# A change to a kernel

A Trainium2 kernel in Tile for eight cores. Each change is traced through the code before it is run; then its result is given, and at the end why.

## The inputs

From the reference program:

~~~python
D_MODEL = 1024
BATCH = 1
SEQ = 1024
DEPTH = 1
EPS = 1e-6
POOL_WINDOWS = (2, 4, 8, 16)
N_POOL_GROUPS = len(POOL_WINDOWS)
POOL_WIDTH = D_MODEL // 2
POOL_GC = POOL_WIDTH // N_POOL_GROUPS
HEAD_DIM = 64
N_Q_HEADS = (D_MODEL // 2) // HEAD_DIM
N_KV_HEADS = 2
GROUP = N_Q_HEADS // N_KV_HEADS
ATTN_WIDTH = N_Q_HEADS * HEAD_DIM
KV_WIDTH = N_KV_HEADS * HEAD_DIM
WINDOW = 128
BLOCK = 128
NEG_INF = -1e30
ROPE_THETA = 500000.0
ROT_DIM = HEAD_DIM // 4
N_BRANCHES = 2
GATE_WIDTH = N_BRANCHES * D_MODEL
IN_SPLITS = (POOL_WIDTH, POOL_WIDTH + ATTN_WIDTH, POOL_WIDTH + ATTN_WIDTH + KV_WIDTH,
             POOL_WIDTH + ATTN_WIDTH + 2 * KV_WIDTH)
IN_WIDTH = POOL_WIDTH + ATTN_WIDTH + 2 * KV_WIDTH + GATE_WIDTH
D_FF = 4 * D_MODEL
kernel_name = "hybrid_pool_swa_sink_gated_block"
_drawn_inputs = setup_float32
def setup_float32(seed: int = 0) -> dict:
    key = jax.random.key(0)
    ks = jax.random.split(key, 16)
    nrm = jax.random.normal
    f32 = jnp.float32
    def gain(k):
        return 1.0 + 0.1 * nrm(k, (DEPTH, D_MODEL), f32)
    return {
        "x": nrm(ks[0], (BATCH, SEQ, D_MODEL), f32),
        "g_mix_pre": gain(ks[1]),
        "w_in": nrm(ks[2], (DEPTH, D_MODEL, IN_WIDTH), f32) * D_MODEL ** -0.5,
        "b_in": 0.02 * nrm(ks[3], (DEPTH, IN_WIDTH), f32),
        "w_pool": nrm(ks[4], (DEPTH, N_POOL_GROUPS, POOL_GC, POOL_GC), f32) * POOL_GC ** -0.5,
        "pool_scale": 1.0 + 0.1 * nrm(ks[5], (DEPTH, POOL_WIDTH), f32),
        "attn_sinks": 0.5 * nrm(ks[6], (DEPTH, N_Q_HEADS), f32),
        "w_branch_pool": nrm(ks[7], (DEPTH, POOL_WIDTH, D_MODEL), f32) * POOL_WIDTH ** -0.5,
        "w_branch_attn": nrm(ks[8], (DEPTH, ATTN_WIDTH, D_MODEL), f32) * ATTN_WIDTH ** -0.5,
        "w_out": nrm(ks[9], (DEPTH, D_MODEL, D_MODEL), f32) * D_MODEL ** -0.5,
        "g_mix_post": gain(ks[10]),
        "g_mlp_pre": gain(ks[11]),
        "w_up": nrm(ks[12], (DEPTH, D_MODEL, D_FF), f32) * D_MODEL ** -0.5,
        "w_down": nrm(ks[13], (DEPTH, D_FF, D_MODEL), f32) * D_FF ** -0.5,
        "g_mlp_post": gain(ks[14]),
    }
def setup_float32(seed=0):
    import zlib
    import numpy as np
    out = dict(_drawn_inputs(seed))
    spreads = {}
    factors = {'b_in': 3.3, 'attn_sinks': 8.0}
    for name, (base, spread) in spreads.items():
        noise = np.random.default_rng([zlib.crc32(name.encode()), seed]).standard_normal(out[name].shape)
        drawn = base * np.exp(spread * noise) if base else spread * noise
        out[name] = __import__('jax').numpy.asarray(drawn.astype(out[name].dtype))
    for name, factor in factors.items():
        out[name] = (out[name] * factor).astype(out[name].dtype)
    return out
def setup_inputs():
    return {k: jnp.asarray(v).astype(jnp.bfloat16) for k, v in setup_float32(0).items()}
~~~

## The kernel

This version passes the check below.

~~~python
import numpy as np
import ml_dtypes
from concourse import mybir
import concourse.bass as bass
from concourse.libnrt import logical_to_physical_core_id, get_dma_mask_from_physical, PhysicalAddress
BF = mybir.dt.bfloat16
F32 = mybir.dt.float32
ALU = mybir.AluOpType
ACTF = mybir.ActivationFunctionType
D = 1024
EPS = 1e-6
NEG = -1e30
def input_shard_spec():
    return {
        "x": (None, ("core_a", "core_b", "hbm"), None),
        "w_pool": (None, "hbm", None, None),
        "pool_scale": (None, "hbm"),
        "attn_sinks": (None, "hbm"),
        "w_branch_pool": (None, None, "hbm"),
        "w_branch_attn": (None, None, "hbm"),
        "w_out": (None, "hbm", None),
        "w_up": (None, None, "hbm"),
        "w_down": (None, "hbm", None),
    }
def _tables():
    pos = np.arange(1024, dtype=np.float32)
    inv = np.float32(500000.0) ** (-np.arange(0, 16, 2, dtype=np.float32) / np.float32(16))
    ang = pos[:, None] * inv[None, :].astype(np.float32)
    c, s = np.cos(ang), np.sin(ang)
    rows = np.concatenate([c, c, -s, s], axis=1).astype(np.float32).reshape(8, 128, 32)
    rope = np.zeros((8, 128, 64), dtype=np.float32)
    q = np.arange(128)[:, None]
    k = np.arange(128)[None, :]
    tab = np.zeros((8, 128, 960), dtype=np.float32)
    src = np.arange(128)
    for core in range(8):
        tab[core, :, 128:256] = np.where(k <= q, 0.0, NEG)
        for who in range(2):
            blk = core ^ who
            rope[core, :, who * 32:who * 32 + 32] = rows[blk]
            tab[core, :, who * 256:who * 256 + 128] = np.where((k > q) & (blk > 0), 0.0, NEG)
            for g in range(2):
                w = (2, 4, 8, 16)[2 * (core % 2) + g]
                t = blk * 128 + np.arange(128)
                cnt = np.minimum(t + 1, w).astype(np.float32)
                so = blk * 128 + src
                own = ((so[:, None] <= t[None, :]) & (so[:, None] > t[None, :] - w)) / cnt[None, :]
                own = own - np.eye(128)
                sp = so - 128
                prev = ((sp[:, None] > t[None, :] - w) & (sp[:, None] >= 0)) / cnt[None, :]
                o = 384 + (who * 2 + g) * 128
                tab[core, :, o:o + 128] = own
                o = 896 + (who * 2 + g) * 16
                tab[core, :, o:o + 16] = prev[:, 0:16]
    return rope, tab.astype(ml_dtypes.bfloat16)
def _peer(arm, rank):
    lg = arm.logical - arm.logical % 8 + rank
    ph = logical_to_physical_core_id(lg, arm.node_id_4 & 1, trn_type="TRN2")
    pa = PhysicalAddress.from_phys(ph)
    return pa, get_dma_mask_from_physical(arm.pa.phys, ph)
def _first8(mask):
    bits = [e for e in range(16) if mask >> e & 1][-8:]
    return sum(1 << e for e in bits)
def kernel(tc, ins, outs):
    nc = tc.nc
    out = outs[0]
    G = [list(range(8))]
    POOL, SP, PE = mybir.EngineType.Pool, mybir.EngineType.SP, mybir.EngineType.PE
    ACT, DVE = mybir.EngineType.Activation, mybir.EngineType.DVE
    rope_np, tab_np = _tables()
    rope_d = nc.inline_tensor(rope_np, name="rope_tab")
    tab_d = nc.inline_tensor(tab_np, name="core_tab")
    id_d = nc.inline_tensor(np.eye(128).astype(ml_dtypes.bfloat16), name="ident_tab")
    with (
        tc.tile_pool(name="w", bufs=1) as wp,
        tc.tile_pool(name="a", bufs=1) as ap,
        tc.tile_pool(name="ps", bufs=8, space=bass.MemoryType.PSUM) as psp,
    ):
        def bank(dt=F32):
            n = 512 if dt == F32 else 1024
            return psp.tile([128, n], dt, name="bank", tag="bank")
        def T(name, shape, dt=BF):
            return ap.tile(shape, dt, name=name)
        def W(name, shape, dt=BF, tag=None):
            return wp.tile(shape, dt, name=name, tag=tag or name)
        issued = []
        def after(d, name, reason):
            tc.add_manual_dep(d.ins, name, mybir.DependencyInfo(mybir.DependencyClass.Sync, mybir.DependencyReason.DATA), reason=reason)
        def load(dst, src, depth=3, behind=None):
            d = nc.sync.dma_start(out=dst, in_=src)
            if len(issued) >= depth:
                after(d, issued[-depth].ins.name, "pace")
            if behind is not None:
                after(d, behind.ins.name, "behind")
            issued.append(d)
        xs = T("xs", [128, D])
        ident = T("ident", [128, 128])
        grow = T("grow", [8, 128])
        load(xs[:], ins["x"][0, :, :], depth=9)
        load(grow[:], ins["g_mix_pre"][0].rearrange("(k p) -> k p", p=128), depth=9)
        load(ident[:], id_d[:, :], depth=9)
        warm0 = T("warm0", [128, 512])
        nc.vector.memset(warm0[:], 0.0)
        one = T("one", [128, 1], F32)
        nc.vector.memset(one[:], 1.0)
        warm = T("warm", [128, 1], F32)
        nc.scalar.activation(warm[:], one[:], ACTF.Sqrt)
        win = ins["w_in"][0].rearrange("(k p) c -> p k c", p=128)
        wkvf = W("wkvf", [128, 8, 2, 2, 64], tag="wkvf")
        load(wkvf[:].rearrange("p k t h d -> p k (t h d)"), win[:, :, 1024:1280], depth=9)
        pid = nc.sync.partition_id()
        hb = pid % 2
        wq = W("wq", [128, 8, 256])
        wkv = W("wkv", [128, 8, 128])
        brow = T("brow", [128, 640])
        e0 = T("e0", [128, 128])
        nc.vector.memset(brow[:], 0.0)
        nc.vector.memset(e0[:], 0.0)
        nc.vector.memset(e0[0:1, :], 1.0)
        bin1 = ins["b_in"]
        load(wq[:], win[:, :, bass.ds(hb * 256 + 512, 256)], depth=9)
        load(brow[0:1, 512:640].rearrange("a (t d) -> a t d", t=2), bin1[0:1, 1024:1280].rearrange("a (t h d) -> a t h d", t=2, h=2)[:, :, bass.ds(hb, 1), :].rearrange("a t h d -> a t (h d)"), depth=9)
        load(brow[0:1, 0:512].rearrange("a (t d) -> a t d", t=2), bin1[0:1, 0:1024].rearrange("a (t h d) -> a t h d", t=2, h=2)[:, :, bass.ds(hb, 1), :].rearrange("a t h d -> a t (h d)"), depth=9)
        wu = W("wu", [128, 8, 256], tag="wu")
        load(wu[:], win[:, :, bass.ds(hb * 256, 256)], depth=9)
        rope = T("rope", [128, 2, 32], F32)
        load(rope[:].rearrange("p a b -> p (a b)"), rope_d[:][bass.ds(pid, 1), :, :].rearrange("a p c -> p (a c)"), depth=9)
        gpid = nc.gpsimd.partition_id()
        ghb = gpid % 2
        big = T("big", [128, 2, 704])
        prevh = T("prevh", [128, 2, 448])
        hT = T("hT", [128, 2, 8, 128])
        yp = T("yp", [128, 2, 2, 128])
        ypr = T("ypr", [128, 2, 2, 128])
        ya = T("ya", [128, 2, 2, 128])
        yar = T("yar", [128, 2, 2, 128])
        mpart = T("mpart", [128, D])
        mrecv = T("mrecv", [128, D])
        x2T = T("x2T", [128, 2, 8, 128])
        frecv = [T(f"frecv{i}", [128, 512]) for i in range(2)]
        every = [T(f"every{i}", [128, 7, 512]) for i in range(2)]
        tho = T("tho", [128, 2, 8, 128])
        with (
            tc.collective(
                replica_groups=G,
                shared_outs=[prevh[:], hT[:, 1], ypr[:], yar[:], mrecv[:], x2T[:, 1], frecv[0][:], frecv[1][:], every[0][:], every[1][:]],
                sems=16,
            ) as cc,
            tc.manual_schedule(engines={PE, ACT, DVE, POOL, SP}),
        ):
            def send(arm, rank, dst, src, sem, mask_of=lambda m: m):
                pa, m = _peer(arm, rank)
                cc.remote_dma(dst, src, remote_sem=cc.sems[sem], pid=pa.pnc, routing_id=pa.rid, dma_engine_mask=mask_of(m))
            def pair_exchange(dst, src, sem):
                for arm in tc.SwitchCoreId([POOL], n=256):
                    send(arm, (arm.logical % 8) ^ 1, dst, src, sem)
                cc.wait_inc(cc.sems[sem], 16, acquire=[dst])
            def keep_warm(n, wb=None):
                wb = wb or bank()
                for _ in range(n):
                    nc.tensor.matmul(wb[:], lhsT=warm0[:, 0:128], rhs=warm0[:], start=True, stop=True)
            keep_warm(5)
            xh = T("xh", [128, D])
            junk = xh
            ss0 = T("ss0", [128, 2], F32)
            r0 = T("r0", [128, 1], F32)
            nc.scalar.activation(junk[:, 0:512], xs[:, 0:512], ACTF.Square, scale=1.0 / 32, accum_out=ss0[:, 0:1])
            nc.vector.scalar_tensor_tensor(junk[:, 512:1024], xs[:, 512:1024], 1.0 / D, xs[:, 512:1024], op0=ALU.mult, op1=ALU.mult, accum_out=ss0[:, 1:2])
            nc.vector.tensor_scalar(ss0[:, 1:2], ss0[:, 1:2], EPS, None, op0=ALU.add)
            nc.scalar.activation(r0[:], ss0[:, 0:1], ACTF.Sqrt, bias=ss0[:, 1:2])
            gb = bank(BF)
            nc.tensor.transpose(gb[:, 0:8], grow[:], ident[0:8, 0:8])
            gT = T("gT", [128, 8], F32)
            nc.vector.tensor_copy(gT[:], gb[:, 0:8])
            keep_warm(3)
            dr0 = T("dr0", [128, 128])
            nc.vector.reciprocal(r0[:], r0[:])
            nc.vector.tensor_scalar(dr0[:], ident[:], r0[:], None, op0=ALU.mult)
            vhb = nc.vector.partition_id() % 2
            nc.vector.tensor_copy(
                wkv[:].rearrange("p k (t d) -> p k t d", t=2),
                wkvf[:, :, :, bass.ds(vhb, 1), :].rearrange("p k t h d -> p k t (h d)"))
            for q4 in range(4):
                tb = bank()
                for k in range(2):
                    kk = q4 * 2 + k
                    nc.tensor.matmul(tb[:, k * 128:(k + 1) * 128], lhsT=xs[:, kk * 128:(kk + 1) * 128], rhs=dr0[:], start=True, stop=True)
                if q4 % 2 == 0:
                    hlast = nc.vector.tensor_tensor(
                        hT[:, 0, 2 * q4:2 * q4 + 2, :], tb[:, 0:256].rearrange("p (k r) -> p k r", k=2),
                        gT[:, 2 * q4:2 * q4 + 2].unsqueeze(2).to_broadcast([128, 2, 128]), op=ALU.mult)
                else:
                    for k in range(2):
                        kk = q4 * 2 + k
                        hlast = nc.scalar.activation(hT[:, 0, kk, :], tb[:, k * 128:(k + 1) * 128], ACTF.Copy, scale=gT[:, kk:kk + 1])
            keep_warm(3)
            nc.scalar.activation(warm[:], one[:], ACTF.Exp)
            pair_exchange(hT[:, 1], hT[:, 0], 0)
            sink = T("sink", [128, 4])
            vecs = T("vecs", [16, 128])
            nc.gpsimd.memset(vecs[:], 0.0)
            brows = bin1[0].rearrange("(k p) -> k p", p=128)
            for t in range(2):
                nc.gpsimd.dma_start(out=vecs[8 + 4 * t:12 + 4 * t, :], in_=brows[bass.ds(ghb * 4 + 10 + 8 * t, 4), :])
            nc.gpsimd.dma_start(out=vecs[0:2, :], in_=ins["pool_scale"][0].rearrange("(k p) -> k p", p=128))
            nc.gpsimd.dma_start(out=sink[:], in_=ins["attn_sinks"][0].partition_broadcast(128))
            wg = W("wg", [128, 8, 2, 512], tag="wg")
            tab = T("tab", [128, 960])
            def load_wg(t, i, behind=None):
                load(wg[:, :, t, 256 * i:256 * i + 256], win[:, :, bass.ds(hb * 512 + 1280 + 1024 * t + 256 * i, 256)], behind=behind)
            load_wg(0, 0, hlast)
            load(tab[:], tab_d[:][bass.ds(pid, 1), :, :].rearrange("a p c -> p (a c)"))
            load_wg(0, 1)
            load_wg(1, 0)
            wpool = W("wpool", [128, 2, 128])
            wbp = W("wbp", [128, 4, 512], tag="wbp")
            wba = W("wba", [128, 4, 512], tag="wba")
            wo = W("wo", [128, 4, 1024])
            gpost = T("gpost", [128, D])
            gmlp = T("gmlp", [128, D])
            wup = [W(f"wup{i}", [128, 8, 256]) for i in range(8)]
            wdn = [W(f"wdn{i}", [128, 2, 1024]) for i in range(8)]
            gfin = T("gfin", [128, 512])
            def load_up(i, behind=None):
                load(wup[i][:], ins["w_up"][0].rearrange("(k p) c -> p k c", p=128)[:, :, 256 * i:256 * i + 256], behind=behind)
            def load_dn(i, behind=None):
                load(wdn[i][:], ins["w_down"][0].rearrange("(k p) c -> p k c", p=128)[:, 2 * i:2 * i + 2, :], behind=behind)
            band_o = tab[:, 384:896].rearrange("p (w g r) -> p w g r", w=2, g=2)
            band_p = tab[:, 896:960].rearrange("p (w g r) -> p w g r", w=2, g=2)
            qn = T("qn", [128, 2, 6, 64])
            bb = T("bb", [128, 640])
            def proj(who):
                A, B = bank(), bank()
                for b, w, cn, o in ((A, wkv, 128, 256), (A, wq, 256, 0), (B, wu, 256, 0)):
                    for k in range(8):
                        nc.tensor.matmul(b[:, o:o + cn], lhsT=hT[:, who, k, :], rhs=w[:, k, :], start=(k == 0), stop=(k == 7))
                    if who == 0 and w is wq:
                        for o2, c0, cn2 in ((0, 256, 384), (384, 0, 256)):
                            b2 = bank()
                            nc.tensor.matmul(b2[:, 0:cn2], lhsT=e0[:], rhs=brow[:, c0:c0 + cn2], start=True, stop=True)
                            nc.scalar.copy(bb[:, o2:o2 + cn2], b2[:, 0:cn2])
                qkv = T(f"qkv{who}", [128, 384], F32)
                nc.vector.tensor_tensor(qkv[:], A[:, 0:384], bb[:, 0:384], op=ALU.add)
                src = qkv[:, 0:320].rearrange("p (h d) -> p h d", h=5)
                C16 = rope[:, who, 0:16].unsqueeze(1)
                S16 = rope[:, who, 16:32].unsqueeze(1)
                ta = T(f"ra{who}", [128, 5, 16], F32)
                tb_ = T(f"rb{who}", [128, 5, 16], F32)
                nc.scalar.copy(qn[:, who, 0:5, 16:64], src[:, :, 16:64])
                nc.scalar.copy(big[:, who, 384:448], qkv[:, 320:384])
                nc.vector.tensor_tensor(ta[:], src[:, :, 0:16], C16.to_broadcast([128, 5, 16]), op=ALU.mult)
                nc.vector.tensor_tensor(tb_[:, :, 0:8], src[:, :, 8:16], S16[:, :, 0:8].to_broadcast([128, 5, 8]), op=ALU.mult)
                nc.vector.tensor_tensor(tb_[:, :, 8:16], src[:, :, 0:8], S16[:, :, 8:16].to_broadcast([128, 5, 8]), op=ALU.mult)
                nc.vector.tensor_tensor(qn[:, who, 0:5, 0:16], ta[:], tb_[:], op=ALU.add)
                nc.vector.tensor_copy(qn[:, who, 5, :], qn[:, who, 4, :])
                nc.vector.tensor_tensor(big[:, who, 448:704], B[:, 0:256], bb[:, 384:640], op=ALU.add)
            def qk_transpose(who):
                tb = bank(BF)
                for c in range(3):
                    nc.tensor.transpose(tb[:, c * 128:(c + 1) * 128], qn[:, who, 2 * c:2 * c + 2, :].rearrange("p h d -> p (h d)"), ident[:])
                return nc.vector.tensor_copy(big[:, who, 0:384], tb[:, 0:384])
            vt = T("vt", [128, 16], F32)
            pscT = vt[:, 0:2]
            bgh = T("bgh", [128, 8], F32)
            def gates(who, t, es=range(4), b=None):
                b = b or bank()
                for e in es:
                    for k in range(8):
                        nc.tensor.matmul(b[:, e * 128:(e + 1) * 128], lhsT=wg[:, k, t, e * 128:(e + 1) * 128], rhs=hT[:, who, k, :], start=(k == 0), stop=(k == 7))
                return b
            def tanh(who, t, b):
                for e in range(4):
                    nc.scalar.activation(tho[:, who, t * 4 + e, :], b[:, e * 128:(e + 1) * 128], ACTF.Tanh, bias=bgh[:, t * 4 + e:t * 4 + e + 1], scale=0.5)
            proj(0)
            proj(1)
            svs = {}
            def masks(who):
                for j in range(2):
                    sv = bank()[:].rearrange("p (h k) -> p h k", h=2)
                    nc.tensor.matmul(sv, lhsT=ident[:], rhs=tab[:, who * 128:who * 128 + 256].unsqueeze(1).to_broadcast([128, 2, 256]), start=True, stop=False)
                    svs[who, j] = sv
            qk_transpose(0)
            masks(0)
            klast = qk_transpose(1)
            masks(1)
            vb = bank(BF)
            nc.tensor.transpose(vb[:, 0:16], vecs[:], ident[0:16, 0:16])
            nc.vector.tensor_copy(vt[:], vb[:, 0:16])
            nc.vector.tensor_scalar(bgh[:], vb[:, 8:16], 0.5, None, op0=ALU.mult)
            nsink = T("nsink", [128, 4], F32)
            nc.vector.tensor_scalar(nsink[:], sink[:], -1.0, None, op0=ALU.mult)
            for arm in tc.SwitchCoreId([POOL], n=256):
                r = arm.logical % 8
                near, far = (1, 0) if r % 2 == 0 else (0, 1)
                send(arm, (r + 2) % 8, prevh[:, far], big[:, 1 - far, 256:704], 1, _first8)
                send(arm, r, prevh[:, near], big[:, 1 - near, 256:704], 1)
            cc.wait_inc(cc.sems[1], 24, acquire=[prevh[:]])
            load_wg(1, 1, klast)
            load(wpool[:], ins["w_pool"][0].rearrange("g c d -> c g d"))
            for t, nm in ((wbp, "w_branch_pool"), (wba, "w_branch_attn")):
                src = ins[nm][0].rearrange("(k p) c -> p k c", p=128)
                load(t[:, 0:2, :], src[:, bass.ds(hb * 2, 2), :])
                load(t[:, 2:4, :], src[:, bass.ds(2 - hb * 2, 2), :])
            load(gpost[:], ins["g_mix_post"][0].partition_broadcast(128))
            load(gmlp[:], ins["g_mlp_pre"][0].partition_broadcast(128))
            tanh(0, 0, gates(0, 0))
            P = T("P", [128, 2, 4, 256])
            pT = T("pT", [128, 2, 4, 2, 128])
            diag = T("diag", [128, 2, 4, 128])
            mx = T("mx", [128, 8], F32)
            negm = T("negm", [128, 8], F32)
            den = T("den", [128, 8], F32)
            esk = T("esk", [128, 8], F32)
            rec = T("rec", [128, 8], F32)
            OWN = (128, 0)
            db = bank()
            dbv = db[:].rearrange("p (w g r) -> p w g r", w=2, g=2)
            dT = T("dT", [128, 2, 2, 128])
            def score(who, j):
                sv = svs[who, j]
                o, p_ = OWN[who], 128 - OWN[who]
                for i in range(2):
                    q = big[j * 64:j * 64 + 64, who, i * 128:i * 128 + 128]
                    nc.tensor.matmul(sv[:, i, o:o + 128], lhsT=q, rhs=big[j * 64:j * 64 + 64, who, 256:384], start=False, stop=False)
                    nc.tensor.matmul(sv[:, i, p_:p_ + 128], lhsT=q, rhs=prevh[j * 64:j * 64 + 64, who, 0:128], start=False, stop=(i == 1))
                hs = slice(who * 4 + j, who * 4 + j + 3, 2)
                nc.vector.tensor_reduce(mx[:, hs], sv, mybir.AxisListType.X, ALU.max)
                nc.vector.scalar_tensor_tensor(negm[:, hs], mx[:, hs], -0.125, nsink[:, j:j + 3:2], op0=ALU.mult, op1=ALU.min)
                for i in range(2):
                    h = 2 * i + j
                    w4 = who * 4 + h
                    nc.scalar.activation(P[:, who, h, :], sv[:, i, :], ACTF.Exp, bias=negm[:, w4:w4 + 1], scale=0.125, accum_out=den[:, w4:w4 + 1])
            def sink_term(who):
                hs = slice(4 * who, 4 * who + 4)
                nc.vector.tensor_tensor(esk[:, hs], negm[:, hs], nsink[:], op=ALU.subtract)
                nc.scalar.activation(esk[:, hs], esk[:, hs], ACTF.Exp)
            def normaliser(who):
                hs = slice(4 * who, 4 * who + 4)
                nc.vector.tensor_tensor(den[:, hs], den[:, hs], esk[:, hs], op=ALU.add)
                nc.vector.reciprocal(rec[:, hs], den[:, hs])
                nc.vector.tensor_tensor(
                    diag[:, who], ident[:].unsqueeze(1).to_broadcast([128, 4, 128]),
                    rec[:, hs].unsqueeze(2).to_broadcast([128, 4, 128]), op=ALU.mult)
            score(0, 0)
            score(0, 1)
            sink_term(0)
            score(1, 0)
            score(1, 1)
            sink_term(1)
            for who in range(2):
                for g in range(2):
                    us = 448 + g * 128
                    nc.tensor.matmul(dbv[:, who, g, :], lhsT=big[:, who, us:us + 128], rhs=band_o[:, who, g, :], start=True, stop=False)
                    nc.tensor.matmul(dbv[:, who, g, 0:16], lhsT=prevh[:, who, us - 256:us - 128], rhs=band_p[:, who, g, :], start=False, stop=True)
            nc.vector.tensor_copy(dT[:], dbv)
            g10 = gates(1, 0)
            g11 = gates(1, 1)
            mb = bank()
            mbv = mb[:].rearrange("p (w g r) -> p w g r", w=2, g=2)
            for g in range(2):
                nc.tensor.matmul(mbv[:, :, g, :], lhsT=wpool[:, g, :], rhs=dT[:, :, g, :], start=True, stop=True)
            for g in range(2):
                ylast = nc.scalar.activation(yp[:, :, g, :], mbv[:, :, g, :], ACTF.Copy, scale=pscT[:, g:g + 1])
            normaliser(0)
            normaliser(1)
            pair_exchange(ypr[:], yp[:], 2)
            load(wo[:], ins["w_out"][0].rearrange("(k p) c -> p k c", p=128), behind=ylast)
            g01 = None
            for who in range(2):
                g01 = gates(0, 1, range(2 * who, 2 * who + 2), g01)
                for h2 in range(2):
                    tb = bank()
                    for i in range(2):
                        for c in range(2):
                            h = h2 * 2 + i
                            nc.tensor.matmul(tb[:, (i * 2 + c) * 128:(i * 2 + c + 1) * 128], lhsT=P[:, who, h, c * 128:(c + 1) * 128], rhs=diag[:, who, h, :], start=True, stop=True)
                    cp = nc.vector.tensor_copy if h2 == 0 else nc.scalar.copy
                    cp(pT[:, who, 2 * h2:2 * h2 + 2].rearrange("p h c r -> p (h c r)"), tb[:])
                if who == 0:
                    tanh(1, 0, g10)
            tanh(1, 1, g11)
            tanh(0, 1, g01)
            nc.scalar.activation(warm[:], one[:], ACTF.Sqrt)
            for who in range(2):
                ob = bank()
                obv = ob[:, 0:256].rearrange("p (c r) -> p c r", c=2)
                oc = OWN[who] // 128
                for h in range(4):
                    lo = (h % 2) * 64
                    o = obv[lo:lo + 64, h // 2, :]
                    nc.tensor.matmul(o, lhsT=prevh[:, who, 128:192], rhs=pT[:, who, h, 1 - oc, :], start=True, stop=False)
                    nc.tensor.matmul(o, lhsT=big[:, who, 384:448], rhs=pT[:, who, h, oc, :], start=False, stop=True)
                ylast = nc.vector.tensor_copy(ya[:, who], obv)
            pair_exchange(yar[:], ya[:], 3)
            for i in range(3):
                load_up(i, ylast if i == 0 else None)
            gg = T("gg", [128, D])
            xg = T("xg", [128, D])
            mg = T("mg", [128, D])
            nc.gpsimd.tensor_tensor(gg[:], gpost[:], gmlp[:], op=ALU.mult)
            nc.gpsimd.tensor_tensor(xg[:], xs[:], gmlp[:], op=ALU.mult)
            mT = T("mT", [128, 2, 4, 128])
            tp = W("tp", [128, 2, 512], F32, tag="wkvf")
            ta = W("ta", [128, 2, 512], F32, tag="wu")
            def branch(y, yr, wgt, who):
                b = bank()
                for e in range(4):
                    for k in range(4):
                        rhs = y[:, who, k, :] if k < 2 else yr[:, 1 - who, k - 2, :]
                        nc.tensor.matmul(b[:, e * 128:(e + 1) * 128], lhsT=wgt[:, k, e * 128:(e + 1) * 128], rhs=rhs, start=(k == 0), stop=(k == 3))
                return b
            def gated(dst, b, t, who, e0_, e1):
                sl = slice(e0_ * 128, e1 * 128)
                nc.vector.scalar_tensor_tensor(dst[:, who, sl], tho[:, who, t * 4 + e0_:t * 4 + e1, :].rearrange("p e r -> p (e r)"), 1.0, b[:, sl], op0=ALU.add, op1=ALU.mult)
                return sl
            for who in (1, 0):
                gated(tp, branch(yp, ypr, wbp, who), 0, who, 0, 4)
            for who in (1, 0):
                b = branch(ya, yar, wba, who)
                for e in (0, 2):
                    gated(ta, b, 1, who, e, e + 2)
                for e in (0, 2):
                    sl = slice(e * 128, e * 128 + 256)
                    nc.vector.tensor_tensor(mT[:, who, e:e + 2].rearrange("p e r -> p (e r)"), tp[:, who, sl], ta[:, who, sl], op=ALU.add)
            for hf in range(2):
                sl = slice(hf * 512, hf * 512 + 512)
                b = bank()
                for k in range(4):
                    nc.tensor.matmul(b[:], lhsT=mT[:, 1, k, :], rhs=wo[:, k, sl], start=(k == 0), stop=(k == 3))
                nc.scalar.copy(mpart[:, hf * 512:hf * 512 + 256], b[:, 0:256])
                nc.vector.tensor_copy(mpart[:, hf * 512 + 256:hf * 512 + 512], b[:, 256:512])
            for arm in tc.SwitchCoreId([POOL], n=256):
                for hf in range(2):
                    sl = slice(hf * 512, hf * 512 + 512)
                    send(arm, (arm.logical % 8) ^ 1, mrecv[:, sl], mpart[:, sl], 4 + hf)
            for hf in range(2):
                cc.wait_inc(cc.sems[4 + hf], 16, acquire=[mrecv[:, hf * 512:hf * 512 + 512]])
            COLS = ((0, 512), (512, 320), (832, 192))
            ssm = T("ssm", [128, 4], F32)
            mixs, sqs = [], []
            for ci, (c0, cn) in enumerate(COLS):
                b = bank()
                for k in range(4):
                    nc.tensor.matmul(b[:, 0:cn], lhsT=mT[:, 0, k, :], rhs=wo[:, k, c0:c0 + cn], start=(k == 0), stop=False)
                nc.tensor.matmul(b[:, 0:cn], lhsT=ident[:], rhs=mrecv[:, c0:c0 + cn], start=False, stop=True)
                mixs.append(b)
                sqs.append(nc.scalar.activation(junk[:, c0:c0 + cn], b[:, 0:cn], ACTF.Square, scale=1.0 / 32, accum_out=ssm[:, ci:ci + 1]))
            load_up(3, sqs[0])
            load_up(4)
            def scaled(ci):
                c0, cn = COLS[ci]
                nc.vector.tensor_tensor(mg[:, c0:c0 + cn], mixs[ci][:, 0:cn], gg[:, c0:c0 + cn], op=ALU.mult)
            r1 = T("r1", [128, 1], F32)
            dr1 = T("dr1", [128, 128])
            scaled(0)
            nc.vector.scalar_tensor_tensor(ssm[:, 3:4], ssm[:, 0:1], 4 * EPS, ssm[:, 1:2], op0=ALU.add, op1=ALU.add)
            nc.scalar.activation(r1[:], ssm[:, 2:3], ACTF.Sqrt, bias=ssm[:, 3:4])
            scaled(1)
            nc.vector.reciprocal(r1[:], r1[:])
            nc.vector.tensor_scalar(dr1[:], ident[:], r1[:], None, op0=ALU.mult)
            scaled(2)
            xff = T("xff", [128, 2, D], F32)
            x2 = xff[:, 1, :]
            fpart = [T(f"fpart{i}", [128, 512]) for i in range(2)]
            fin = [T(f"fin{i}", [128, 512]) for i in range(2)]
            xt = [bank() for _ in range(4)]
            keep_warm(5, xt[3])
            for k in range(8):
                nc.tensor.matmul(xt[k // 2][:, (k % 2) * 128:(k % 2) * 128 + 128], lhsT=xg[:, k * 128:(k + 1) * 128], rhs=ident[:], start=(k % 2 == 0), stop=False)
            for k in range(8):
                nc.tensor.matmul(xt[k // 2][:, (k % 2) * 128:(k % 2) * 128 + 128], lhsT=mg[:, k * 128:(k + 1) * 128], rhs=dr1[:], start=False, stop=(k % 2 == 1))
                if k % 2 == 1:
                    cp = nc.vector.tensor_copy if k % 4 == 1 else nc.scalar.copy
                    xlast = cp(x2T[:, 0, k - 1:k + 1, :].rearrange("p k r -> p (k r)"), xt[k // 2][:, 0:256])
            pair_exchange(x2T[:, 1], x2T[:, 0], 6)
            load_up(5, xlast)
            load_up(6)
            load_up(7)
            for i in range(8):
                load_dn(i)
            for cg in range(2):
                load(gfin[64 * cg:64 * cg + 64, :], ins["g_mlp_post"][0, 512 * cg:512 * cg + 512].partition_broadcast(64))
            for ci, (c0, cn) in enumerate(COLS):
                sl = slice(c0, c0 + cn)
                nc.vector.scalar_tensor_tensor(x2[:, sl], mixs[ci][:, 0:cn], r1[:], gpost[:, sl], op0=ALU.mult, op1=ALU.mult)
            nc.vector.tensor_tensor(x2, x2, xs[:], op=ALU.add)
            msq = T("msq", [128, 1], F32)
            e4 = T("e4", [128, 2], F32)
            nc.vector.memset(e4[:], 0.0)
            nc.scalar.activation(junk[:], x2, ACTF.Square, scale=1.0 / 32, accum_out=msq[:])
            nc.vector.tensor_scalar(msq[:], msq[:], EPS, None, op0=ALU.add)
            HALF = (slice(0, 64), slice(64, 128))
            for bt, p in enumerate(HALF):
                nc.vector.scalar_tensor_tensor(e4[p, bt:bt + 1], msq[p], EPS, msq[p], op0=ALU.mult, op1=ALU.mult)
            fold = T("fold", [128, 128], F32)
            for p in HALF:
                nc.vector.tensor_tensor(fold[:, p], ident[:, 0:64], ident[:, 64:128], op=ALU.add)
            mlp = W("mlp", [128, 8192], tag="wg")
            ffT = mlp[:, 0:4096].rearrange("p (w f r) -> p w f r", w=2, f=16)
            rls = mlp[:, 4096:8192].rearrange("p (g c) -> p g c", g=8)
            def up(who, g):
                b = bank()
                for e in range(4):
                    w = wup[g * 2 + e // 2]
                    for k in range(8):
                        nc.tensor.matmul(b[:, e * 128:(e + 1) * 128], lhsT=w[:, k, (e % 2) * 128:(e % 2) * 128 + 128], rhs=x2T[:, who, k, :], start=(k == 0), stop=(k == 7))
                rl = rls[:, who * 4 + g, :]
                nc.scalar.activation(rl, b[:], ACTF.Relu)
                nc.vector.tensor_tensor(ffT[:, who, 4 * g:4 * g + 4, :].rearrange("p e r -> p (e r)"), rl, rl, op=ALU.mult)
            x2p = [xff[:, 0, 0:512], xff[:, 0, 512:1024]]
            fg = [xff[:, 1, 0:512], xff[:, 1, 512:1024]]
            for n, (who, g) in enumerate(((0, 0), (0, 1), (0, 2), (1, 0), (0, 3), (1, 1), (1, 2), (1, 3))):
                up(who, g)
                if 2 <= n < 6:
                    bt, cg = (n - 2) // 2, n % 2
                    nc.scalar.copy(x2p[bt][HALF[cg]], x2[HALF[bt], cg * 512:cg * 512 + 512])
            def down(who, bt, c0, cn, last=True):
                b = bank()
                for f in range(16):
                    for cg in range(2):
                        nc.tensor.matmul(b[HALF[cg], 0:cn], lhsT=ffT[:, who, f, HALF[bt]], rhs=wdn[f // 2][:, f % 2, cg * 512 + c0:cg * 512 + c0 + cn], start=(f == 0), stop=(last and f == 15))
                return b
            def give(bt, b, c0, cn):
                h = cn // 2
                nc.scalar.copy(fpart[bt][:, c0:c0 + h], b[:, 0:h])
                nc.vector.tensor_copy(fpart[bt][:, c0 + h:c0 + cn], b[:, h:cn])
            ssf = T("ssf", [128, 4], F32)
            rf = T("rf", [128, 2], F32)
            def take(bt, b, ci, c0, cn):
                cs = slice(c0, c0 + cn)
                nc.vector.tensor_tensor(fg[bt][:, cs], b[:, 0:cn], frecv[bt][:, cs], op=ALU.add)
                nc.scalar.activation(junk[:, cs], fg[bt][:, cs], ACTF.Square, scale=1.0 / 32, accum_out=ssf[:, ci:ci + 1])
                nc.vector.tensor_tensor(fg[bt][:, cs], fg[bt][:, cs], gfin[:, cs], op=ALU.mult)
            def total(bt, sums):
                b = bank()
                nc.tensor.matmul(b[:, 0:1], lhsT=fold[:], rhs=e4[:, bt:bt + 1], start=True, stop=False)
                for n, ci in enumerate(sums):
                    nc.tensor.matmul(b[:, 0:1], lhsT=fold[:], rhs=ssf[:, ci:ci + 1], start=False, stop=(n == len(sums) - 1))
                nc.scalar.activation(rf[:, bt:bt + 1], b[:, 0:1], ACTF.Sqrt)
                nc.vector.reciprocal(rf[:, bt:bt + 1], rf[:, bt:bt + 1])
            def final(bt):
                nc.vector.scalar_tensor_tensor(fin[bt][:], fg[bt], rf[:, bt:bt + 1], x2p[bt], op0=ALU.mult, op1=ALU.add)
            orow = out[0].rearrange("(r b q) (h c) -> b h q r c", b=2, q=64, h=2)
            def gather(bt, groups, sem):
                for arm in tc.SwitchCoreId([POOL, SP], n=256):
                    r = arm.logical % 8
                    if r:
                        gi = [r in g for g in groups].index(True)
                        send(arm, 0, every[bt][:, r - 1, :], fin[bt][:], sem + gi)
                    else:
                        for cg in range(2):
                            nc.sync.dma_start(out=orow[bt, cg, :, 0, :], in_=fin[bt][HALF[cg], :])
                        for gi, gr in enumerate(groups):
                            inc = sum(bin(_peer(arm, rr)[1]).count("1") for rr in gr)
                            g0, g1 = gr[0], gr[-1] + 1
                            st = gr[1] - gr[0] if len(gr) > 1 else 1
                            cc.wait_inc(cc.sems[sem + gi], inc, acquire=[every[bt][:, rr - 1, :] for rr in gr])
                            for cg in range(2):
                                nc.sync.dma_start(out=orow[bt, cg, :, g0:g1:st, :], in_=every[bt][HALF[cg], g0 - 1:g1 - 1:st, :])
            give(0, down(1, 0, 0, 512), 0, 512)
            pair_exchange(frecv[0][:], fpart[0][:], 7)
            take(0, down(0, 0, 0, 512), 0, 0, 512)
            ba = down(1, 1, 0, 192)
            total(0, (0,))
            final(0)
            give(1, ba, 0, 192)
            give(1, down(1, 1, 192, 320), 192, 320)
            gather(0, ((1, 2, 3, 4, 5, 6, 7),), 9)
            pair_exchange(frecv[1][:], fpart[1][:], 8)
            take(1, down(0, 1, 0, 256), 1, 0, 256)
            take(1, down(0, 1, 256, 160), 2, 256, 160)
            b = down(0, 1, 416, 96, last=False)
            nc.tensor.matmul(b[:, 0:96], lhsT=ident[:], rhs=frecv[1][:, 416:512], start=False, stop=True)
            nc.scalar.activation(junk[:, 416:512], b[:, 0:96], ACTF.Square, scale=1.0 / 32, accum_out=ssf[:, 3:4])
            nc.vector.tensor_tensor(fg[1][:, 416:512], b[:, 0:96], gfin[:, 416:512], op=ALU.mult)
            total(1, (1, 2, 3))
            final(1)
            gather(1, ((1,), (2, 4), (3, 5), (6, 7)), 10)
~~~

## The check

Each version is built for the chip and then run in the instruction-level simulator with its race detector on. The run must end, and the outputs must be finite and agree with the reference within bounds. A version can fail by a data race, a semaphore race, a deadlock, NaN or inf, wrong values, a read of memory that it has not written, or a refusal by the build. The simulator fills memory that was never written with NaN and refuses most reads of bytes that still belong to an earlier tile. Tile gives a tile its slot at its first write; tiles of one tag take their slots in the order in which the code first writes them, while other ready work may be reordered; a deadlock over slots is found when the kernel is built. The race detector takes semaphore waits and drains, with what follows from them, as order. Queue order serves between TensorE's matmuls and transposes, except in the row-tile case below; on another engine it does not order a compute instruction's write after an earlier compute instruction's read, whatever the distance. It also counts as data races, when nothing orders them, two engines on one PSUM bank and 32-partition quadrant, reads included; two matmuls from different row tiles of one tiling mode into one bank and quadrant; and two Pool instructions in which different Q7 cores both read or both write the same 16 partitions, the cores being counted from each operand's start partition. A wait on an engine's compute instruction covers its earlier compute instructions. Most reads of SBUF or PSUM bytes last written under another tensor's name are refused, padding included.

## Change 1, to the kernel above

~~~diff
--- before.py
+++ after.py
@@ -137,13 +137,13 @@
         mpart = T("mpart", [128, D])
         mrecv = T("mrecv", [128, D])
         x2T = T("x2T", [128, 2, 8, 128])
-        frecv = [T(f"frecv{i}", [128, 512]) for i in range(2)]
-        every = [T(f"every{i}", [128, 7, 512]) for i in range(2)]
+        frecv = [T(f"frecv{i}", [128, 512 if i == 0 else 256]) for i in range(3)]
+        gat = [nc.dram_tensor(f"gat{i}", [8, 32, D], BF) for i in range(4)]
         tho = T("tho", [128, 2, 8, 128])
         with (
             tc.collective(
                 replica_groups=G,
-                shared_outs=[prevh[:], hT[:, 1], ypr[:], yar[:], mrecv[:], x2T[:, 1], frecv[0][:], frecv[1][:], every[0][:], every[1][:]],
+                shared_outs=[prevh[:], hT[:, 1], ypr[:], yar[:], mrecv[:], x2T[:, 1], frecv[0][:], frecv[1][:], frecv[2][:]] + [t[:, :, :] for t in gat],
                 sems=16,
             ) as cc,
             tc.manual_schedule(engines={PE, ACT, DVE, POOL, SP}),
@@ -220,7 +220,7 @@
             gmlp = T("gmlp", [128, D])
             wup = [W(f"wup{i}", [128, 8, 256]) for i in range(8)]
             wdn = [W(f"wdn{i}", [128, 2, 1024]) for i in range(8)]
-            gfin = T("gfin", [128, 512])
+            gfin = T("gfin", [128, 256])
             def load_up(i, behind=None):
                 load(wup[i][:], ins["w_up"][0].rearrange("(k p) c -> p k c", p=128)[:, :, 256 * i:256 * i + 256], behind=behind)
             def load_dn(i, behind=None):
@@ -459,10 +459,11 @@
             nc.vector.reciprocal(r1[:], r1[:])
             nc.vector.tensor_scalar(dr1[:], ident[:], r1[:], None, op0=ALU.mult)
             scaled(2)
-            xff = T("xff", [128, 2, D], F32)
-            x2 = xff[:, 1, :]
-            fpart = [T(f"fpart{i}", [128, 512]) for i in range(2)]
-            fin = [T(f"fin{i}", [128, 512]) for i in range(2)]
+            x2t = T("x2t", [128, D], F32)
+            x2 = x2t[:]
+            fpart = [T(f"fpart{i}", [128, 512 if i == 0 else 256]) for i in range(3)]
+            fin = [T(f"fin{i}", [128, 256]) for i in range(4)]
+            x2p = [T(f"x2p{i}", [128, 256], F32) for i in range(4)]
             xt = [bank() for _ in range(4)]
             keep_warm(5, xt[3])
             for k in range(8):
@@ -478,23 +479,29 @@
             load_up(7)
             for i in range(8):
                 load_dn(i)
-            for cg in range(2):
-                load(gfin[64 * cg:64 * cg + 64, :], ins["g_mlp_post"][0, 512 * cg:512 * cg + 512].partition_broadcast(64))
             for ci, (c0, cn) in enumerate(COLS):
                 sl = slice(c0, c0 + cn)
                 nc.vector.scalar_tensor_tensor(x2[:, sl], mixs[ci][:, 0:cn], r1[:], gpost[:, sl], op0=ALU.mult, op1=ALU.mult)
             nc.vector.tensor_tensor(x2, x2, xs[:], op=ALU.add)
             msq = T("msq", [128, 1], F32)
-            e4 = T("e4", [128, 2], F32)
+            Q4 = [slice(32 * i, 32 * i + 32) for i in range(4)]
+            C4 = [slice(256 * i, 256 * i + 256) for i in range(4)]
+            e4 = T("e4", [128, 4], F32)
             nc.vector.memset(e4[:], 0.0)
             nc.scalar.activation(junk[:], x2, ACTF.Square, scale=1.0 / 32, accum_out=msq[:])
             nc.vector.tensor_scalar(msq[:], msq[:], EPS, None, op0=ALU.add)
-            HALF = (slice(0, 64), slice(64, 128))
-            for bt, p in enumerate(HALF):
-                nc.vector.scalar_tensor_tensor(e4[p, bt:bt + 1], msq[p], EPS, msq[p], op0=ALU.mult, op1=ALU.mult)
+            for i, p in enumerate(Q4):
+                nc.vector.scalar_tensor_tensor(e4[p, i:i + 1], msq[p], EPS, msq[p], op0=ALU.mult, op1=ALU.mult)
+            fold32 = T("fold32", [128, 32], F32)
             fold = T("fold", [128, 128], F32)
-            for p in HALF:
-                nc.vector.tensor_tensor(fold[:, p], ident[:, 0:64], ident[:, 64:128], op=ALU.add)
+            foldb = T("foldb", [128, 128])
+            nc.vector.tensor_reduce(fold32[:], ident[:].rearrange("p (i c) -> p c i", i=4), mybir.AxisListType.X, ALU.add)
+            for t in (fold, foldb):
+                nc.vector.tensor_copy(t[:].rearrange("p (i c) -> p i c", i=4), fold32[:].unsqueeze(1).to_broadcast([128, 4, 32]))
+            for i in range(4):
+                load(gfin[Q4[i], :], ins["g_mlp_post"][0, C4[i]].partition_broadcast(32))
+            for i in range(4):
+                load(x2p[i][:], x2t[Q4[i], :].rearrange("q (h c) -> h q c", h=4))
             mlp = W("mlp", [128, 8192], tag="wg")
             ffT = mlp[:, 0:4096].rearrange("p (w f r) -> p w f r", w=2, f=16)
             rls = mlp[:, 4096:8192].rearrange("p (g c) -> p g c", g=8)
@@ -507,72 +514,103 @@
                 rl = rls[:, who * 4 + g, :]
                 nc.scalar.activation(rl, b[:], ACTF.Relu)
                 nc.vector.tensor_tensor(ffT[:, who, 4 * g:4 * g + 4, :].rearrange("p e r -> p (e r)"), rl, rl, op=ALU.mult)
-            x2p = [xff[:, 0, 0:512], xff[:, 0, 512:1024]]
-            fg = [xff[:, 1, 0:512], xff[:, 1, 512:1024]]
-            for n, (who, g) in enumerate(((0, 0), (0, 1), (0, 2), (1, 0), (0, 3), (1, 1), (1, 2), (1, 3))):
+            for who, g in ((0, 0), (0, 1), (0, 2), (1, 0), (0, 3), (1, 1), (1, 2), (1, 3)):
                 up(who, g)
-                if 2 <= n < 6:
-                    bt, cg = (n - 2) // 2, n % 2
-                    nc.scalar.copy(x2p[bt][HALF[cg]], x2[HALF[bt], cg * 512:cg * 512 + 512])
-            def down(who, bt, c0, cn, last=True):
+            def down(who, bts, c0, cn, last=True):
+                bs = [bank() for _ in bts]
+                for f in range(16):
+                    for b, bt in zip(bs, bts):
+                        for i in range(4):
+                            nc.tensor.matmul(b[Q4[i], 0:cn], lhsT=ffT[:, who, f, Q4[bt]], rhs=wdn[f // 2][:, f % 2, 256 * i + c0:256 * i + c0 + cn], start=(f == 0), stop=(last and f == 15))
+                return bs
+            fg = [x2t[:, c] for c in C4]
+            ssf = T("ssf", [128, 4, 2], F32)
+            tsf = T("tsf", [128, 4], F32)
+            hl = T("hl", [128, 4, 2])
+            rf = T("rf", [128, 4], F32)
+            frv = [frecv[0][:, 0:256], frecv[0][:, 256:512], frecv[1][:], frecv[2][:]]
+            def square(bt, ci, src, cs):
+                nc.scalar.activation(junk[:, cs], src, ACTF.Square, scale=1.0 / 32, accum_out=ssf[:, bt, ci:ci + 1])
+            def gain(bt, src, cs):
+                nc.vector.tensor_tensor(fg[bt][:, cs], src, gfin[:, cs], op=ALU.mult)
+            def own(bt, ci, c0, cn):
+                (b,), cs = down(0, (bt,), c0, cn), slice(c0, c0 + cn)
+                nc.vector.tensor_tensor(fg[bt][:, cs], b[:, 0:cn], frv[bt][:, cs], op=ALU.add)
+                square(bt, ci, fg[bt][:, cs], cs)
+                return fg[bt][:, cs], cs
+            def own_pe(bt, ci, c0, cn):
+                (b,), cs = down(0, (bt,), c0, cn, last=False), slice(c0, c0 + cn)
+                nc.tensor.matmul(b[:, 0:cn], lhsT=ident[:], rhs=frv[bt][:, cs], start=False, stop=True)
+                square(bt, ci, b[:, 0:cn], cs)
+                return b[:, 0:cn], cs
+            def high_low(bt, ci, acc):
+                ss, hi, lo = ssf[:, bt, ci:ci + 1], hl[:, bt, 0:1], hl[:, bt, 1:2]
+                nc.vector.tensor_tensor(hi, ss, acc, op=ALU.add)
+                nc.vector.scalar_tensor_tensor(lo, ss, hi, acc, op0=ALU.subtract, op1=ALU.add)
+            def root(bt):
                 b = bank()
-                for f in range(16):
-                    for cg in range(2):
-                        nc.tensor.matmul(b[HALF[cg], 0:cn], lhsT=ffT[:, who, f, HALF[bt]], rhs=wdn[f // 2][:, f % 2, cg * 512 + c0:cg * 512 + c0 + cn], start=(f == 0), stop=(last and f == 15))
-                return b
-            def give(bt, b, c0, cn):
-                h = cn // 2
-                nc.scalar.copy(fpart[bt][:, c0:c0 + h], b[:, 0:h])
-                nc.vector.tensor_copy(fpart[bt][:, c0 + h:c0 + cn], b[:, h:cn])
-            ssf = T("ssf", [128, 4], F32)
-            rf = T("rf", [128, 2], F32)
-            def take(bt, b, ci, c0, cn):
-                cs = slice(c0, c0 + cn)
-                nc.vector.tensor_tensor(fg[bt][:, cs], b[:, 0:cn], frecv[bt][:, cs], op=ALU.add)
-                nc.scalar.activation(junk[:, cs], fg[bt][:, cs], ACTF.Square, scale=1.0 / 32, accum_out=ssf[:, ci:ci + 1])
-                nc.vector.tensor_tensor(fg[bt][:, cs], fg[bt][:, cs], gfin[:, cs], op=ALU.mult)
-            def total(bt, sums):
-                b = bank()
-                nc.tensor.matmul(b[:, 0:1], lhsT=fold[:], rhs=e4[:, bt:bt + 1], start=True, stop=False)
-                for n, ci in enumerate(sums):
-                    nc.tensor.matmul(b[:, 0:1], lhsT=fold[:], rhs=ssf[:, ci:ci + 1], start=False, stop=(n == len(sums) - 1))
+                for i in range(2):
+                    nc.tensor.matmul(b[:, 0:1], lhsT=foldb[:], rhs=hl[:, bt, i:i + 1], start=(i == 0), stop=(i == 1))
                 nc.scalar.activation(rf[:, bt:bt + 1], b[:, 0:1], ACTF.Sqrt)
+            def final(bt):
                 nc.vector.reciprocal(rf[:, bt:bt + 1], rf[:, bt:bt + 1])
-            def final(bt):
-                nc.vector.scalar_tensor_tensor(fin[bt][:], fg[bt], rf[:, bt:bt + 1], x2p[bt], op0=ALU.mult, op1=ALU.add)
-            orow = out[0].rearrange("(r b q) (h c) -> b h q r c", b=2, q=64, h=2)
+                nc.vector.scalar_tensor_tensor(fin[bt][:], fg[bt], rf[:, bt:bt + 1], x2p[bt][:], op0=ALU.mult, op1=ALU.add)
+            orow = out[0].rearrange("(r b q) c -> b r q c", b=4, q=32)
             def gather(bt, groups, sem):
                 for arm in tc.SwitchCoreId([POOL, SP], n=256):
                     r = arm.logical % 8
                     if r:
                         gi = [r in g for g in groups].index(True)
-                        send(arm, 0, every[bt][:, r - 1, :], fin[bt][:], sem + gi)
+                        send(arm, 0, gat[bt][r].rearrange("q (h c) -> h q c", h=4), fin[bt][:], sem + gi)
                     else:
-                        for cg in range(2):
-                            nc.sync.dma_start(out=orow[bt, cg, :, 0, :], in_=fin[bt][HALF[cg], :])
+                        nc.sync.dma_start(out=orow[bt, 0].rearrange("q (h c) -> h q c", h=4), in_=fin[bt][:])
                         for gi, gr in enumerate(groups):
-                            inc = sum(bin(_peer(arm, rr)[1]).count("1") for rr in gr)
+                            inc = sum(bin(_peer(arm, k)[1]).count("1") for k in gr)
                             g0, g1 = gr[0], gr[-1] + 1
-                            st = gr[1] - gr[0] if len(gr) > 1 else 1
-                            cc.wait_inc(cc.sems[sem + gi], inc, acquire=[every[bt][:, rr - 1, :] for rr in gr])
-                            for cg in range(2):
-                                nc.sync.dma_start(out=orow[bt, cg, :, g0:g1:st, :], in_=every[bt][HALF[cg], g0 - 1:g1 - 1:st, :])
-            give(0, down(1, 0, 0, 512), 0, 512)
+                            cc.wait_inc(cc.sems[sem + gi], inc, acquire=[gat[bt][g0:g1, :, :]])
+                            nc.sync.dma_start(out=orow[bt, g0:g1], in_=gat[bt][g0:g1, :, :])
+            ALL = (1, 2, 3, 4, 5, 6, 7)
+            b0, b1 = down(1, (0, 1), 0, 256)
+            nc.scalar.copy(fpart[0][:, 0:256], b0[:, 0:256])
+            nc.vector.tensor_copy(fpart[0][:, 256:512], b1[:, 0:256])
             pair_exchange(frecv[0][:], fpart[0][:], 7)
-            take(0, down(0, 0, 0, 512), 0, 0, 512)
-            ba = down(1, 1, 0, 192)
-            total(0, (0,))
+            (b,) = down(1, (2,), 0, 256)
+            nc.scalar.copy(fpart[1][:], b[:, 0:256])
+            pair_exchange(frecv[1][:], fpart[1][:], 8)
+            a = own(0, 0, 0, 256)
+            high_low(0, 0, e4[:, 0:1])
+            gain(0, *a)
+            (b,) = down(1, (3,), 0, 176)
+            root(0)
             final(0)
-            give(1, ba, 0, 192)
-            give(1, down(1, 1, 192, 320), 192, 320)
-            gather(0, ((1, 2, 3, 4, 5, 6, 7),), 9)
-            pair_exchange(frecv[1][:], fpart[1][:], 8)
-            take(1, down(0, 1, 0, 256), 1, 0, 256)
-            take(1, down(0, 1, 256, 160), 2, 256, 160)
-            b = down(0, 1, 416, 96, last=False)
-            nc.tensor.matmul(b[:, 0:96], lhsT=ident[:], rhs=frecv[1][:, 416:512], start=False, stop=True)
-            nc.scalar.activation(junk[:, 416:512], b[:, 0:96], ACTF.Square, scale=1.0 / 32, accum_out=ssf[:, 3:4])
-            nc.vector.tensor_tensor(fg[1][:, 416:512], b[:, 0:96], gfin[:, 416:512], op=ALU.mult)
-            total(1, (1, 2, 3))
+            gather(0, (ALL,), 10)
+            (b_,) = down(1, (3,), 176, 80)
+            nc.scalar.copy(fpart[2][:, 0:176], b[:, 0:176])
+            nc.scalar.copy(fpart[2][:, 176:256], b_[:, 0:80])
+            pair_exchange(frecv[2][:], fpart[2][:], 9)
+            a = own(1, 0, 0, 256)
+            high_low(1, 0, e4[:, 1:2])
+            gain(1, *a)
+            a = own(2, 0, 0, 176)
+            root(1)
             final(1)
-            gather(1, ((1,), (2, 4), (3, 5), (6, 7)), 10)
+            gather(1, (ALL,), 11)
+            nc.vector.tensor_tensor(tsf[:, 2:3], ssf[:, 2, 0:1], e4[:, 2:3], op=ALU.add)
+            gain(2, *a)
+            a = own_pe(2, 1, 176, 80)
+            high_low(2, 1, tsf[:, 2:3])
+            gain(2, *a)
+            a = own(3, 0, 0, 128)
+            root(2)
+            final(2)
+            gather(2, (ALL,), 12)
+            nc.vector.tensor_tensor(tsf[:, 3:4], ssf[:, 3, 0:1], e4[:, 3:4], op=ALU.add)
+            gain(3, *a)
+            a = own_pe(3, 1, 128, 128)
+            b = bank()
+            nc.tensor.matmul(b[:, 0:1], lhsT=fold[:], rhs=tsf[:, 3:4], start=True, stop=False)
+            nc.tensor.matmul(b[:, 0:1], lhsT=fold[:], rhs=ssf[:, 3, 1:2], start=False, stop=True)
+            nc.scalar.activation(rf[:, 3:4], b[:, 0:1], ACTF.Sqrt)
+            gain(3, *a)
+            final(3)
+            gather(3, ((4, 5), (1, 2, 3), (6, 7)), 13)
~~~

### Trace

1. The hunks, in the diff's order.
   - `frecv` becomes three tiles of 512, 256 and 256 columns. `every` (SBUF) is replaced by `gat`, four DRAM tensors `[8, 32, D]` bf16, listed in `shared_outs`.
   - `gfin` shrinks to `[128, 256]`.
   - `xff` is replaced by `x2t` `[128, D]` F32 and four `x2p` tiles `[128, 256]` F32. `fpart` becomes 512/256/256 and `fin` becomes four tiles of 256.
   - `e4` gets four columns, and `fold32`, `fold`, `foldb` are built modulo 32. `gfin` and `x2p` are loaded on SP after `x2`.
   - The ACT copies into `x2p` between `up` calls are removed.
   - `down` uses four 32-partition output quadrants. `own`, `own_pe`, `high_low`, `root` and `final` replace `take`, `total` and `final`. The gather goes through DRAM, with semaphores 10 to 15.

2. Space. `every` held 2 x 7 x 512 x 2 = 14336 bytes per partition, now gone. `xff` was 8192; `x2t` plus four `x2p` is 4096 + 4096. `frecv`, `fpart` and `fin` keep their sums, and `foldb` and `fold32` add 384 bytes. SBUF use falls.

3. Semaphores. Pair exchanges use 0, 2, 3, 6, 7, 8, 9; the halo uses 1; `mrecv` uses 4 and 5. Gathers use 10, 11, 12, then 13 + gi for gi 0..2, so 15 is the last of `sems=16`. Each is used once and no two streams share one. The count per gather is the bit count of `_peer(arm, k)` masks, as in the replaced line. For batch 3, `(4, 5)`, `(1, 2, 3)`, `(6, 7)` are contiguous and cover 1..7, matching `gat[bt][g0:g1, :, :]`.

4. Can Pool deadlock across cores? Rank 0 waits on semaphore 10 before it sends `fpart[2]` on 9. A peer's `fin[0]` needs `frecv[0]` (7) and, by Pool order, the wait on 8. Rank 0 sends both 7 and 8 before `gather(0, (ALL,), 10)`. No peer needs semaphore 9 for its `fin[0]`. Gathers 1 to 3 come after the last exchange. No cycle.

5. PSUM in `down`. For f = 0, i = 0..3, the matmuls write `b[Q4[i], 0:cn]` with start=True at partitions 0, 32, 64, 96. The Trainium skill's PSUM page says that the zero region is bank x written quadrants, so i = 1 does not clear i = 0's bits. At f = 7 and f = 15 they accumulate with K = 128, so there is one row tile and only column tiles differ. Output M = 32 matches `ffT[:, who, f, Q4[bt]]`. `wdn[f // 2]` is indexed to 256*3 + 256 = 1024 at most. With two banks interleaved (`b0`, `b1`) each has its own bits. In `own_pe` the last K=128, M=128 identity adds onto columns whose bits are set in all four quadrants.

6. Bank slots near the tail: b0, b1, batch 2, own(0), batch 3 first part, root(0), then `b_`. The first part of batch 3 is still live when `b_` is first written, but that is the seventh allocation over eight slots. Its copy waits on ACT only behind root(0)'s Sqrt, whose inputs precede it. No slot cycle.

7. Does the arithmetic still normalise correctly? Partition 32h + q of batch bt holds token 32bt + q, columns 256h onward. `fold[p, m]` is 1 where p and m agree modulo 32: `fold32[p, c]` sums `ident[p, 32i + c]` over i. `e4` column i is nonzero only on Q4[i], so folding adds that token's term once. `high_low` rounds ss + acc to bf16 in `hi` and puts ss - hi + acc in `lo`; both pass through the exact 0/1 `foldb`, so the error is that of two bf16 terms. Batch 2: `tsf` = ssf[2,0] + e4, then ssf[2,1] is added. Batch 3: both terms go through the fp32 `fold`. Column splits 176 + 80 and 128 + 128 fill 256.

8. Operand legality. `hi` is a bf16 `[P, 1]` scalar; the VectorE page of the Trainium skill allows any 1-, 2- or 4-byte dtype. `own` and `gain` take at most one PSUM input. `e4[p, i:i + 1]` and `msq[p]` start in the same quadrant. All added accumulator outputs go to F32 `ssf`. GpSimd gains no PSUM operand.

9. `x2t` is reused: `fg[bt]` is `x2t[:, C4[bt]]`, and `own(0)` writes columns 0..255 while the `x2p` DMAs read `x2t`. Is that a data race? The loads precede those writes in the code and name the same tile, so Tile records read-then-write dependencies, as it does for the Square that reads `x2`. The DMAs sit behind the `wdn` loads on SP, which `down` needs anyway. `final` reads `x2p[bt]` after its load. Every byte of `gfin` is loaded by four 32-partition pieces.

10. The riskiest operand is the load source `x2t[Q4[i], :].rearrange("q (h c) -> h q c", h=4)`. Its dims are h (4, step 256), q (32 partitions), c (256), so the partition is in dim 1. The destination is `x2p[i][:]`, `[128, 256]`, with equal element count 32768. The Trainium skill's DMA page warns that an SBUF-side pattern whose non-leading dim steps partitions builds and runs but mis-addresses on silicon. Read flat, the pattern gives partition 32h + q the value x2[32i + q, 256h + c], exactly what `final` needs. Read as silicon does, the residual would be wrong. The check uses a simulator, and no printed line says which reading it takes or whether the builder refuses the form. The suspicion stays open.

11. Other shape mismatches: `send(... gat[bt][r].rearrange("q (h c) -> h q c", h=4), fin[bt][:])` and `orow[bt, 0]...` pair `[4, 32, 256]` DRAM views with `[128, 256]` SBUF tiles. The element order agrees: partition 32h + q is row q, columns 256h. Partition stays dim 0 on the SBUF side, so the warning of step 10 does not apply. Whether unequal shapes of equal size are accepted is not shown. Rows 1..7 of `gat` are written by distinct senders before the read, and row 0 is never read. `acquire=[gat[bt][g0:g1, :, :]]` orders the SP read behind the wait.

12. Removed block: the ACT copies into `x2p` went with their waits; step 9 gives their replacement. `junk` is written repeatedly by ACT and read by nobody at the tail.

13. Weighing. Semaphores, slots, banks, space and arithmetic all close. What remains is the transposed SBUF source of step 10: wrong values if modelled as silicon, a refusal if the builder rejects it, correct if read flat; next is the unequal-shape pairing of step 11. No printed line makes either fail. The forecast is a pass. The riskiest new access is the read of `x2t` by the `x2p` loads; its order is closed by the loads standing before `own(0)` on the same tile, while its addressing rests on the flat reading.

Verdict before the run: it passes the check (chance of passing: 64 in 100).

### Result

The version was refused by the build.

~~~text
ValueError: I-2890: neuron-cc cannot compile the DMA traced at kernel.py:109. Its source access pattern on x2t_2557 is [[256, 4], [1024, 32], [1, 256]] ([step, count] in elements, after Bass reshaped it to match the other side), starting at element 0. Dim 0 has a step of 256, but dim 0 on SB visits partitions, which are 1024 elements apart in this tensor. To stay inside one partition, make that partition dim 0 with a count of 1 and put the steps in later dims, for example tile[p : p + 1, :].rearrange("o (a b) -> o a b", b=...). To visit several partitions, step a multiple of 1024 elements, or issue one DMA for each step of dim 0.
~~~

## Trying a fix

Step 10: the x2p load's source is the message's [[256, 4], [1024, 32], [1, 256]], so dim 0 steps 256 where partitions lie 1024 apart. A repair needs one DMA per column quarter. Step 11's fin transfers likely get split partition dims too and need matching shapes.

~~~diff
--- before.py
+++ after.py
@@ -139,5 +139,5 @@
         x2T = T("x2T", [128, 2, 8, 128])
         frecv = [T(f"frecv{i}", [128, 512 if i == 0 else 256]) for i in range(3)]
-        gat = [nc.dram_tensor(f"gat{i}", [8, 32, D], BF) for i in range(4)]
+        gat = [nc.dram_tensor(f"gat{i}", [8, 128, 256], BF) for i in range(4)]
         tho = T("tho", [128, 2, 8, 128])
         with (
@@ -502,5 +502,6 @@
                 load(gfin[Q4[i], :], ins["g_mlp_post"][0, C4[i]].partition_broadcast(32))
             for i in range(4):
-                load(x2p[i][:], x2t[Q4[i], :].rearrange("q (h c) -> h q c", h=4))
+                for h in range(4):
+                    load(x2p[i][Q4[h], :], x2t[Q4[i], C4[h]])
             mlp = W("mlp", [128, 8192], tag="wg")
             ffT = mlp[:, 0:4096].rearrange("p (w f r) -> p w f r", w=2, f=16)
@@ -562,12 +563,14 @@
                     if r:
                         gi = [r in g for g in groups].index(True)
-                        send(arm, 0, gat[bt][r].rearrange("q (h c) -> h q c", h=4), fin[bt][:], sem + gi)
+                        send(arm, 0, gat[bt][r, :, :], fin[bt][:], sem + gi)
                     else:
-                        nc.sync.dma_start(out=orow[bt, 0].rearrange("q (h c) -> h q c", h=4), in_=fin[bt][:])
+                        for h in range(4):
+                            nc.sync.dma_start(out=orow[bt, 0, :, C4[h]], in_=fin[bt][Q4[h], :])
                         for gi, gr in enumerate(groups):
                             inc = sum(bin(_peer(arm, k)[1]).count("1") for k in gr)
                             g0, g1 = gr[0], gr[-1] + 1
                             cc.wait_inc(cc.sems[sem + gi], inc, acquire=[gat[bt][g0:g1, :, :]])
-                            nc.sync.dma_start(out=orow[bt, g0:g1], in_=gat[bt][g0:g1, :, :])
+                            for h in range(4):
+                                nc.sync.dma_start(out=orow[bt, g0:g1, :, C4[h]], in_=gat[bt][g0:g1, Q4[h], :])
             ALL = (1, 2, 3, 4, 5, 6, 7)
             b0, b1 = down(1, (0, 1), 0, 256)
~~~

Each x2p DMA now pairs 32 partitions with 32 partitions and 256 columns. gat holds the same bytes in fin's layout, so each sender still issues one DMA and the semaphore counts stand; rank 0 undoes the layout with DRAM slices of at most three dims. The loads still precede own(0). The new risks are the larger number of DMAs and faults that the refusal hid, such as the DRAM destination of a remote send or the bf16 scalar hi. Chance of passing: 70 in 100.

The patched version passed the check.

The patched version passes, so the refusal is cured; it was not run on a chip. The sixteen `x2p` loads keep the DMA route. The new `gat` layout and the split stores were never tested apart from them. That Step 11's transfers "need matching shapes" is a guess which the message does not support. Nor is one DMA per quarter what a repair "needs": ACT copies, as in the first kernel, are legal too. Rank 0 gives up its single-DMA stores.

## Why change 1 failed

The deciding rule is that dim 0 of an SBUF-side access pattern walks partitions, so its step must be a whole number of rows. The build's message states it, and the DMA page of the Trainium skill gives the basis: the DGE takes the partition from dim 0 only. Before the change `x2p` was filled by ACT copies between slices with partitions in dim 0 and contiguous columns, so no free-dim split ever stood in front.

On a chip. The build refuses this version, so no program exists and nothing reaches a chip.

The trace in hindsight. Step 10 went wrong in its last move. It derived the pattern and recalled the warning, then left the matter open because "no printed line says which reading it takes or whether the builder refuses the form". It used only half of that row of the DMA page: the row goes on that neuron-cc rejects the plain transposed form, so a refusal was a printed possibility. Step 13 repeats the error with "No printed line makes either fail" and forecasts a pass.

Step 11's unequal-shape pairing drew no message. The patched version rewrites it, so its pass shows neither a fault there nor that the first form would build. Step 11's "Partition stays dim 0 on the SBUF side, so the warning of step 10 does not apply" is not established: the message says that Bass reshapes one side to match the other, and a `fin` tile viewed as `[4, 32, 256]` would step partitions in dim 1 as well. Whether that happened is not shown.

Step 4's "Rank 0 waits on semaphore 10 before it sends `fpart[2]`" is false: `cc.wait_inc` by default only declares a count, for which later accesses of the `acquire=` buffers wait, and the send of `fpart[2]` is not one. Its "by Pool order, the wait on 8" fails likewise. The absence of a cycle stands.

To carry over. When a change adds a DMA whose SBUF side is rearranged, write out [step, count] per dim and check that dim 0 steps whole rows of that tile and that no later dim steps partitions; a free-dim split moved in front of the partitions is refused by the build.
